# A change to a kernel

A Trainium2 kernel in raw Bass. Each change is traced through the code before it is run; then its result is given, and at the end why.

## The inputs

From the reference program:

~~~python
D_MODEL = 1024
BATCH = 1
SEQ = 256
DEPTH = 2
PLE_DIM = 256
N_NORMS = 6
EPS = 1e-6
D_RNN = 1024
N_RNN_BLOCKS = 16
RNN_BLOCK = D_RNN // N_RNN_BLOCKS
CONV_WIDTH = 4
LRU_C = 8.0
N_DIFF_HEADS = 8
DIFF_HEAD_DIM = 64
DIFF_V_DIM = 2 * DIFF_HEAD_DIM
D_QK = N_DIFF_HEADS * 2 * DIFF_HEAD_DIM
D_ATTN = N_DIFF_HEADS * DIFF_V_DIM
ROPE_THETA = 10000.0
Q_BLOCK = 128
D_FF = 3584
N_EXPERTS = 8
TOP_K = 2
N_DENSE_LAYERS = (DEPTH + 1) // 2
N_MOE_LAYERS = DEPTH // 2
D_IN = 2 * D_RNN + 2 * D_QK + D_ATTN + 2 * D_MODEL
SPLIT_POINTS = (D_RNN, 2 * D_RNN, 2 * D_RNN + D_QK, 2 * D_RNN + 2 * D_QK,
                2 * D_RNN + 2 * D_QK + D_ATTN, 2 * D_RNN + 2 * D_QK + D_ATTN + D_MODEL)
kernel_name = 'hybrid_rglru_diffattn_moe_block'
~~~

The reference program's inputs, by name, type and shape:

~~~text
x: float32 [1, 256, 1024]
p: float32 [2, 1, 256, 256]
positions: int32 [1, 256]
norm_g: float32 [2, 6, 1024]
w_in: float32 [2, 1024, 7168]
conv_w: float32 [2, 4, 1024]
conv_b: float32 [2, 1024]
lru_wa: float32 [2, 16, 64, 64]
lru_ba: float32 [2, 1024]
lru_wx: float32 [2, 16, 64, 64]
lru_bx: float32 [2, 1024]
lru_lam: float32 [2, 1024]
diff_lambda: float32 [2, 4, 64]
subln_g: float32 [2, 128]
w_proj_a: float32 [2, 1024, 1024]
w_proj_b: float32 [2, 1024, 1024]
w_out: float32 [2, 1024, 1024]
ffn_w_gate: float32 [1, 1024, 3584]
ffn_w_up: float32 [1, 1024, 3584]
ffn_w_down: float32 [1, 3584, 1024]
router_w: float32 [1, 1024, 8]
moe_w_gate: float32 [1, 8, 1024, 3584]
moe_w_up: float32 [1, 8, 1024, 3584]
moe_w_down: float32 [1, 8, 3584, 1024]
ple_w_proj: float32 [2, 256, 1024]
ple_w_gate: float32 [2, 1024, 1024]
~~~

## The kernel

This version passes the check below. Parts that the changes do not touch are left out, as marked.

~~~python
import math
from contextlib import ExitStack
import numpy as np
import concourse.bass as bass
from concourse import mybir
ALU = mybir.AluOpType
ACT = mybir.ActivationFunctionType
AX = mybir.AxisListType
F32 = mybir.dt.float32
F32R = mybir.dt.float32r
I32 = mybir.dt.int32
P = 128
D = 1024
# ... lines 14 to 56 left out
def bass_hybrid_rglru_diffattn_moe(nc, x, p, positions, norm_g, w_in, conv_w, conv_b, lru_wa, lru_ba, lru_wx,
# ... lines 58 to 61 left out
    with ctx:
# ... lines 63 to 87 left out
        SPLAM = keep("SPLAM", [P, DEPTH * KT])
        GSUB = keep("GSUB", [P, DEPTH])
# ... lines 90 to 111 left out
        HHL = at("HHL", a0, [P, 2, KT, SEQ], F32R)
        HH, HL = HHL[:, 0], HHL[:, 1]
# ... lines 114 to 131 left out
        Q = at("Q", o_q, [P, KT, SEQ])
        K = at("K", o_q + 8 * KB, [P, KT, SEQ])
        SGB = at("SGB", o_q + 8 * KB, [P, BLK, D])
        V = at("V", o_q + 16 * KB, [P, BLK, D])
        o_sga = o_q + 24 * KB
        SGA = at("SGA", o_sga, [P, BLK, D])
# ... lines 138 to 147 left out
        YBH, YBL = HH, HL
# ... lines 149 to 157 left out
        ZG = (at("ZG0", o_q + 4 * KB, [P, D]), at("ZG1", a1 + 60 * KB, [P, D]), at("ZG2", o_q + 12 * KB, [P, D]),
              at("ZG3", o_q + 4 * KB, [P, D]), at("ZG4", a0 + 52 * KB, [P, D]), at("ZG5", o_q + 12 * KB, [P, D]))
        ZGB = {2: at("ZGB2", o_q + 16 * KB, [P, D]), 5: at("ZGB5", o_sga, [P, D])}
# ... lines 161 to 179 left out
        S = at("S", o_m + 2 * KB, [P, SEQ])
# ... lines 181 to 186 left out
        WNOW = at("WNOW", o_l + 160, [P, 1])
# ... lines 188 to 209 left out
        BZ, DZ, RZ, BX, DX, RC = range(6)
        LAST = STAT[:, 20:21]
        HALVED = STAT[:, 21:23]
# ... lines 213 to 215 left out
        B = [ctx.enter_context(nc.psum_tensor(f"bank{i}", [P, 512], F32)) for i in range(8)]
# ... lines 217 to 295 left out
        s_hf = sem("s_hf")
        s_hh = sem("s_hh")
        s_hl = sem("s_hl")
# ... lines 299 to 344 left out
        m_t = sem("m_t")
        m_th = sem("m_th")
        m_tl = sem("m_tl")
        s_out = sem("s_out")
        def eva(layer, u):
            return 12 * layer + (u + 1 if u < 2 else u - 3)
        def evd(layer, u):
            return 8 * layer + (u - 1 if u < 6 else u - 11)
        def by_tokens(c):
            return c < 2 or 14 <= c < 16 or 20 <= c < 36
        def unit(c, blk):
            return c - c % 2 + blk
        def unit_bank(u):
            return u % 3
        def column_half(c):
            return c // 2 % 2 if c >= 20 else c // 14
        def first_block(layer, c):
            return 10 * layer + (c // 14 if c < 16 else (c - 20) // 2 + 2) + 1
        def rows(w):
            return w.rearrange("(k p) n -> p k n", p=P)
        def straight(bank):
            return bank[:, :].rearrange("p (n a) -> p a n", a=2)
        def by_halves(row):
            return row.rearrange("p (a n) -> p a n", a=2)
        def half(h):
            return slice(512 * h, 512 * h + 512)
        def order(n, b, h):
            return 2 * b + h + 1 if n in (1, 4) else 2 * h + b + 1
        def zcount(n, b, h):
            return 4 * n + order(n, b, h)
        def xcount(n, b, h):
            return 4 * n + 2 * b + h + 1
        def pcount(n, b, h):
# ... lines 378 to 385 stand in the diff
        ROOTS = (0, 2, 4, 5)
        LG, RANK, O1, O2, W1, W2, RK, CNT, TMP = range(9)
        def rt(n):
            return RT[:, n, :, :]
        def rt1(n):
            return RT[:, n, :, 0:1]
        over, count, zero = RT[:, CNT, 0, :], RT[:, CNT, 1, :], RT[:, TMP, 0, :]
        Z_BANK = ((4, 5), (6, 7))
        FIRST_FFN = ((0, 1), (2, 4))
        RING_FFN = ((0, 1), (6, 7), (2, 3))
        M_BANK = ((6, 7), (3, 5))
        PP_BANK = ((0, 4), (1, 5))
        PP_LAST = (5, 0)
        T_BANK = (((4, 6), (5, 7)), ((2, 3), (2, 3)), ((2, 3), (2, 3)), ((6, 7), (2, 3)), ((2, 3), (2, 3)),
                  ((6, 7), (2, 3)))
        TURN_BANK = (3, 7)
        @block.sync
        def _(sp):
            def load(b, jobs, src, k):
                if isinstance(jobs, int) and b + FFN * jobs < RAW:
                    pass
                else:
                    sp.wait_ge(s_lo, 2 * (b - RAW + 1) + 2 * FFN * jobs)
                sp.dma_start(raw[b % RAW][:, :].rearrange("p (k n) -> p k n", k=k), src).then_inc(s_w[b % RAW], 16)
            def mixer(layer):
                b = BASE[layer]
                wi = rows(w_in[layer])
                for c in range(28):
                    if layer == 0 and c == 1:
                        sp.wait_ge(s_ld1, 16 * N_LD1)
                    if layer == 0 and c == 2:
                        sp.dma_start(DL[:, :, :],
                                     diff_lambda.rearrange("l j d -> (l j) d").partition_broadcast(P)).then_inc(s_ld2, 16)
# ... lines 419 to 485 left out
        def _(pool):
# ... lines 487 to 535 left out
            def gain_row(dst, layer, n, s):
                pool.dma_start(dst[:, :], norm_g[layer, n:n + 1].partition_broadcast(P)[:, 0, :]).then_inc(s, 16)
# ... lines 538 to 596 left out
            def chosen():
# ... lines 598 to 600 left out
                link(g.tensor_tensor(rt(W2), rt(O2), rt(O1), ALU.subtract))
# ... lines 602 to 606 left out
            def places():
# ... lines 608 to 612 left out
                link(g.tensor_tensor(shift, count, index, ALU.subtract))
# ... lines 614 to 682 left out
            for b in range(BLK):
                for c, dst in enumerate((FACC, FTWO)):
                    pool.indirect_dma_start(dst[:, b, :], None, y_rows[:, :],
# ... lines 686 to 694 left out
        def _(act):
# ... lines 696 to 702 left out
            def load(dst, src, s):
                act.dma_start(dst, src).then_inc(s, 16)
# ... lines 705 to 713 left out
            def hi(b, jobs=0, parts=range(2)):
                act.wait_ge(s_w[b % RAW], 16 * (b // RAW + 1) + 16 * (FFN // RAW) * jobs)
                for e in parts:
# ... lines 717 to 719 left out
                    nc.scalar.activation(whi[b % SPL][:, r], raw[b % RAW][:, r], ACT.Copy).then_inc(s_hi, 1)
            def gcol(layer, n, t):
                i = (layer * N_NORMS + n) * KT + t
                return V1[:, i:i + 1]
# ... lines 724 to 736 left out
                elif n == 1:
                    if (b, h) == (1, 1):
                        act.wait_ge(s_pe, 2 * (FFN0 + FFN))
                    else:
                        act.wait_ge(s_z, 3 + 2 * b + h)
                    square(B[Z_BANK[b][h]][:, :], ssz(b, h), s_zq)
                else:
                    act.wait_ge(s_zp, pcount(n, b, h))
                    src = FACC if n == 4 else Z[n // 3]
                    square(src[:, b, part(0) if n != 4 and (b, h) == (1, 1) else half(h)], ssz(b, h), s_zq)
            def root_z(n, b):
                act.wait_ge(s_zb, 2 * n + b + 1)
                halved = n in (2, 5) and b == 1
                if halved:
                    act.wait_ge(s_zd, n // 3 + 1)
                else:
                    act.wait_ge(s_zq, zcount(n, b, 1))
                nc.scalar.activation(stat(DZ, b), LAST[:, 0:1] if halved else ssz(b, 1), ACT.Sqrt, bias=stat(BZ, b),
                                     scale=1.0 / D).then_inc(s_zs, 1)
            def square_x(m, b):
                for h in range(2):
                    if m:
                        act.wait_ge(s_xn, xcount(m - 1, b, h))
                    else:
                        act.wait_ge(s_ldx[b], 16)
                    square(X[:, b, half(h)], ssx(b, h), s_xq)
            def root_x(m, b):
                act.wait_ge(s_xb, 2 * m + b + 1)
                act.wait_ge(s_xq, 4 * m + 2 * b + 2)
                nc.scalar.activation(stat(DX, b), ssx(b, 1), ACT.Sqrt, bias=stat(BX, b),
                                     scale=1.0 / D).then_inc(s_xs, 1)
            def gained(m, b, h, dst, s):
                layer, n = m // 3, 2 * (m % 3)
                act.wait_ge(s_tp, tcount(m, b, h))
# ... lines 771 to 779 stand in the diff
                square_x(0, b)
            for b in range(BLK):
                root_x(0, b)
            hi(0)
            act.wait_ge(s_r0, 1)
            act.wait_ge(s_sgn, 4)
            nc.scalar.activation(SIN[:, :], TT[:, 0, :], ACT.Sin, scale=SGN[:, 0:1]).then_inc(s_r1, 1)
            nc.scalar.activation(COS[:, :], TT[:, 1, :], ACT.Sin).then_inc(s_r1, 1)
            act.wait_ge(s_tq, 1)
            nc.scalar.activation(V1[:, :], B[3][:, 0:98], ACT.Copy).then_inc(s_tc, 1)
            nc.scalar.activation(V2[:, :], B[3][:, 128:256], ACT.Copy).then_inc(s_tc, 1)
            act.wait_ge(s_tc, 2)
            high(0, 0, 0)
            high(0, 0, 1)
            hi(1)
            high(0, 1, 0)
            high(0, 1, 1)
            hi(2)
            def constants():
                act.wait_ge(s_c0, 1)
                nc.scalar.activation(SM[:, 0:16], SM[:, 16:32], ACT.Exp).then_inc(s_c1, 1)
                nc.scalar.activation(SM[:, 64:68], SM[:, 68:72], ACT.Exp).then_inc(s_c1, 1)
                for n in range(2):
                    act.wait_ge(s_tq, 2 + n)
                    nc.scalar.activation(PF[:, n, :, :], B[4 + n][:, :].rearrange("p (t s) -> p t s", t=2),
                                         ACT.Copy).then_inc(s_tc, 1)
            tables = [0]
            def table(f):
                if tables[0]:
                    act.wait_ge(s_tb, tables[0])
                tables[0] += 1
                nc.scalar.activation(JUNK[:, :], EPSC[:, :], f).then_inc(s_tb, 1)
            def pair(t, i):
# ... lines 813 to 817 left out
            def by_blocks(dst):
                return dst.rearrange("p t (a n) -> p t a n", a=2)
            def gate_functions(layer, j):
                for t in (2 * j, 2 * j + 1):
                    act.wait_ge(s_gt, KT * layer + t + 1)
                    bank = B[3 if t % 2 == 0 else 7]
                    col = layer * KT + t
                    link(nc.scalar.activation(T2[:, t, :], bank[:, 0:SEQ], ACT.Sigmoid, bias=V2[:, 80 + col:81 + col]))
                    nc.scalar.activation(IG[:, t, :], bank[:, SEQ:], ACT.Sigmoid, bias=V2[:, 96 + col:97 + col])
                    if layer == 0 and t == 0:
                        act.wait_ge(s_c2, 1)
                    nc.scalar.activation(TH[:, t, :], T2[:, t, :], ACT.Tanh,
                                         scale=SPLAM[:, col:col + 1]).then_inc(s_ga, 1)
            def decays(layer, g):
                for t in range(4 * g, 4 * g + 4):
                    col = layer * KT + t
                    ins = nc.scalar.activation(T2[:, t, :], T2[:, t, :], ACT.Exp, scale=SPNEG[:, col:col + 1])
                ins.then_inc(s_al, 1)
            def evict(layer, c, blk):
# ... lines 837 to 842 left out
                if c < 16:
                    act.wait_ge(s_rc, 6 * layer + 2)
                    nc.scalar.activation(by_halves(V[:, blk, half(h)]), src, ACT.Copy,
                                         scale=stat(RC, blk)).then_inc(s_eva, 1)
                else:
# ... lines 848 to 852 left out
                    dst = SGA if c < 24 else SGB
                    nc.scalar.activation(by_halves(dst[:, blk, half(h)]), src, ACT.Tanh,
                                         scale=HALVED[:, blk:blk + 1]).then_inc(s_tg, 1)
            def merged_high(layer, h, blk):
                act.wait_ge(s_mt, 4 * layer + 2 * h + blk + 1)
                nc.scalar.activation(YAH[:, 4 * h:4 * h + 4, P * blk:P * blk + P],
                                     B[M_BANK[h][blk]][:, :].rearrange("p (t s) -> p t s", t=4), ACT.Copy,
                                     scale=0.5).then_inc(s_mh, 1)
            def mixer(layer):
                b = BASE[layer]
                for c in range(MIX - 4):
# ... lines 864 to 868 left out
                    if 0 <= h < HEADS:
# ... lines 870 to 873 left out
                        nc.scalar.activation(WT[:, h % 2, :], B[6][:, 0:384], ACT.Copy).then_inc(s_wc, 1)
                    h = c - 19
                    if 0 <= h < HEADS:
# ... lines 877 to 880 left out
                        nc.scalar.activation(OALL[:, h, :, :], B[7][:, 0:SEQ].rearrange("p (a n) -> p a n", a=2),
                                             ACT.Copy)
# ... lines 883 to 890 left out
                    if 6 <= c < 14:
# ... lines 892 to 895 left out
                        nc.scalar.activation(by_blocks(QT[:, i % 3, :, :]), in_order(c % 3),
                                             ACT.Copy).then_inc(s_eva, 1)
# ... lines 898 to 900 left out
                    elif c == 25:
                        act.wait_ge(s_y, layer + 1)
                        nc.scalar.activation(YAH[:, :, :], GEL[:, :, :], ACT.Copy).then_inc(s_yh, 1)
# ... lines 904 to 912 left out
                    if 0 <= h < HEADS:
# ... lines 914 to 916 left out
                        for m in range(2):
                            nc.scalar.activation(sc[:, P * m:P * m + P], sc[:, P * m:P * m + P], ACT.Exp,
                                                 bias=AMX[:, q, m:m + 1], scale=HD ** -0.5,
                                                 accum_out=ASUM[:, q, m:m + 1])
                        for m in range(2):
                            r = sc[:, SEQ * (m + 1):SEQ * (m + 2)]
                            ins = nc.scalar.activation(r, r, ACT.Exp, bias=AMX[:, q, 2 + m:3 + m], scale=HD ** -0.5,
                                                       accum_out=ASUM[:, q, 2 + m:3 + m])
                        ins.then_inc(s_ex, 1)
                    if c == 27:
                        act.wait_ge(s_oc, HEADS * (layer + 1))
                        nc.scalar.activation(HSD[:, :], HSQ[:, :], ACT.Sqrt, bias=EPSC[:, 0:1],
                                             scale=1.0 / P).then_inc(s_os, 1)
                    if c in (29, 30):
                        g = c - 29
                        act.wait_ge(s_ot, 2 * layer + g + 1)
                        for i in (2 * g, 2 * g + 1):
                            ins = nc.scalar.activation(YBH[:, 2 * i:2 * i + 2, :], bank2(4 + i), ACT.Copy,
                                                       scale=GSUB[:, layer:layer + 1])
# ... lines 936 to 942 left out
            def split_p(layer):
                nc.scalar.activation(PHI[:, :, :], PF[:, layer, :, :], ACT.Copy).then_inc(s_ph, 1)
            def embed(layer, b, h):
# ... lines 946 to 949 left out
                nc.scalar.activation(by_halves(PP[layer][:, b, half(h)]), straight(B[PP_BANK[b][h]]),
                                     ACT.Copy).then_inc(s_pp, 1)
            def gate_part(layer, jobs, q):
# ... lines 953 to 957 left out
                nc.scalar.activation(Z[layer][:, 1, part(q)], B[PP_LAST[q]][:, 0:256], ACT.Sigmoid,
                                     scale=stat(RC, 1)).then_inc(s_pg, 1)
            def gate(layer, jobs, b, h):
# ... lines 961 to 966 left out
                nc.scalar.activation(by_halves(Z[layer][:, b, half(h)]), straight(B[PP_BANK[b][h]]), ACT.Sigmoid,
                                     scale=stat(RC, b)).then_inc(s_pg, 1)
# ... lines 969 to 989 left out
            def dense(s, b, it):
                for n in range(2):
                    nb = b + n + SPL
                    act.wait_ge(s_w[nb % RAW], 16 * (nb // RAW + 1) + 32 * it)
                    for e in range(2):
                        act.wait_ge(s_pe, 2 * (b + n) + e + 1 + 24 * it)
                        r = slice(HC * e, HC * e + HC)
                        nc.scalar.activation(whi[nb % SPL][:, r], raw[nb % RAW][:, r], ACT.Copy).then_inc(s_hi, 1)
# ... lines 998 to 1001 left out
                nc.scalar.activation(FH[:, bass.ds(2 * s, 2), :] if not isinstance(s, int) else pair(FH, s),
                                     FA[:, q, :].rearrange("p (t s) -> p t s", t=2), ACT.Copy).then_inc(f_h, 1)
# ... lines 1004 to 1060 left out
            gained(4, 0, 0, HF, s_hf)
            gained(4, 0, 1, HF, s_hf)
# ... lines 1063 to 1065 left out
            gained(4, 1, 0, HF, s_hf)
            gained(4, 1, 1, HF, s_hf)
# ... lines 1068 to 1074 left out
            def first_high(u):
                act.wait_ge(r_t, u + 1)
                nc.scalar.activation(XGH[:, 4 * u:4 * u + 4, :],
                                     B[TURN_BANK[u]][:, :].rearrange("p (t s) -> p t s", t=4),
                                     ACT.Copy).then_inc(m_gh, 1)
# ... lines 1080 to 1090 left out
            def job(j, last):
                nc.scalar.activation(JUNK[:, :], EPSC[:, :], ACT.Silu)
                for c in range(FFN):
                    if c == FFN - 1:
# ... lines 1095 to 1097 left out
                        for h in range(2):
                            nc.scalar.activation(by_halves(Y[:, half(h)]), straight(B[4 + h]), ACT.Copy,
                                                 scale=WNOW[:, 0:1]).then_inc(m_y, 1)
# ... lines 1101 to 1107 left out
                    if c - 1 in TURN_M:
                        f = TURN_M.index(c - 1)
                        act.wait_ge(m_t, 7 * j + f + 1)
                        nc.scalar.activation(ATH[:, 4 * f:4 * f + 4, :], B[6][:, :].rearrange("p (t s) -> p t s", t=4),
                                             ACT.Copy).then_inc(m_th, 1)
                    if c in TURN_X:
                        u = TURN_X.index(c)
                        act.wait_ge(m_g, 2 * j + u + 1)
                        nc.scalar.activation(XGH[:, 4 * u:4 * u + 4, :],
                                             B[7][:, :].rearrange("p (t s) -> p t s", t=4), ACT.Copy).then_inc(m_gh, 1)
# ... lines 1118 to 1144 left out
            gate_part(1, jobs, 0)
            square_z(5, 0, 1)
            square_z(5, 1, 1)
            gate_part(1, jobs, 1)
            table(ACT.Sqrt)
            root_z(5, 0)
            root_z(5, 1)
        @block.vector
        def _(dve):
            chain = [0]
            def mark(ins):
                chain[0] += 1
                ins.then_inc(s_dc, 1)
                return chain[0]
            def link(ins):
                dve.wait_ge(s_dc, mark(ins))
            v = nc.vector
            def pair(t, i):
                return t[:, 2 * i:2 * i + 2, :]
            def bank2(n):
                return B[n][:, :].rearrange("p (t s) -> p t s", t=2)
            def lo(b, jobs=0):
                for e in range(2):
                    lo_half(b, e, jobs)
            def lo_half(b, e, jobs=0):
                dve.wait_ge(s_hi, 2 * b + e + 1 + 2 * FFN * jobs)
                r = slice(HC * e, HC * e + HC)
                v.tensor_tensor(wlo[b % SPL][:, r], raw[b % RAW][:, r], whi[b % SPL][:, r].bitcast(F32),
                                ALU.subtract).then_inc(s_lo, 1)
            for s, n in ((f_g, 2), (f_a, 2), (m_a, 2), (m_tl, 1)):
                dve.sem_inc(s, n)
            def gcol(layer, n, t):
                i = (layer * N_NORMS + n) * KT + t
# ... lines 1178 to 1191 stand in the diff
            by_power = [0, 0]
            def mean_z(n, b):
                dve.wait_ge(s_zq, zcount(n, b, 0))
                link(v.tensor_scalar(stat(BZ, b), ssz(b, 0), 1.0 / D, EPS, ALU.mult, ALU.add))
                dve.wait_ge(s_zq, zcount(n, b, 1))
                return v.scalar_tensor_tensor(out=stat(BZ, b), in0=ssz(b, 1), scalar=1.0 / D, in1=stat(BZ, b),
                                              op0=ALU.mult, op1=ALU.add)
            def bias_last(n):
                if n == 5:
                    mean_z(n, 1).then_inc(s_zb, 1)
                else:
                    by_power[1] = mark(mean_z(n, 1))
            def mean_last(n):
                dve.wait_ge(s_zd, n // 3 + 1)
                dve.wait_ge(s_dc, by_power[1])
                v.scalar_tensor_tensor(out=stat(BZ, 1), in0=LAST[:, 0:1], scalar=1.0 / D, in1=stat(BZ, 1),
                                       op0=ALU.mult, op1=ALU.add).then_inc(s_zb, 1)
            def mean_x(m, b):
                dve.wait_ge(s_xq, 4 * m + 2 * b + 1)
                link(v.tensor_scalar(stat(BX, b), ssx(b, 0), 1.0 / D, EPS, ALU.mult, ALU.add))
                dve.wait_ge(s_xq, 4 * m + 2 * b + 2)
                v.scalar_tensor_tensor(out=stat(BX, b), in0=ssx(b, 1), scalar=1.0 / D, in1=stat(BX, b), op0=ALU.mult,
                                       op1=ALU.add).then_inc(s_xb, 1)
            def bias_x(m, b):
                dve.wait_ge(s_xq, 4 * m + 2 * b + 1)
                v.tensor_scalar(stat(BX, b), ssx(b, 0), 1.0 / D, EPS, ALU.mult, ALU.add).then_inc(s_xb, 1)
            def inverse_x(m, b):
                dve.wait_ge(s_xs, 2 * ROOTS.index(m) + b + 1)
                v.reciprocal(stat(RC, b), stat(DX, b)).then_inc(s_rc, 1)
            def inverse_row(i, bank):
                dve.wait_ge(s_rt, i)
                link(v.tensor_copy(RINV[:, :], B[bank][:, 0:SEQ]))
            last_g = [[0, 0], [0, 0]]
            def gain_z(n, b, h):
# ... lines 1226 to 1232 left out
                dst = ZGB[n] if b == 1 and n in ZGB else ZG[n]
                if b == 1 and n not in ZGB:
                    dve.wait_ge(s_xn, xcount(n, 0, h))
                last_g[b][h] = mark(v.tensor_tensor(by_halves(dst[:, half(h)]), src, by_halves(GROW[n][:, half(h)]),
# ... lines 1237 to 1250 left out
            def scaled(dst, n):
                src = B[n][:, :].rearrange("p (t n a) -> p t a n", t=2, a=2)
                return v.tensor_tensor(dst.rearrange("p t (a n) -> p t a n", a=2), src,
# ... lines 1254 to 1297 left out
            def rotate(layer, i):
                n = 8 * layer + i
                dst = pair(Q, i) if i < 4 else pair(K, i - 4)
# ... lines 1301 to 1304 left out
                link(v.tensor_tensor(dst, QT[:, i % 3, :, :], cos, ALU.mult))
                v.tensor_tensor(dst, dst, turned, ALU.add).then_inc(s_qr, 1)
# ... lines 1307 to 1337 left out
            def split_heads(layer, g):
                dve.wait_ge(s_ybh, 2 * layer + g + 1)
                for i in (2 * g, 2 * g + 1):
                    ins = v.scalar_tensor_tensor(out=YBL[:, 2 * i:2 * i + 2, :], in0=bank2(4 + i),
                                                 scalar=GSUB[:, layer:layer + 1],
                                                 in1=YBH[:, 2 * i:2 * i + 2, :].bitcast(F32), op0=ALU.mult,
                                                 op1=ALU.subtract)
                ins.then_inc(s_yb, 1)
            def constants():
                dve.wait_ge(s_c1, 2)
                for layer in range(DEPTH):
                    init = 0.8 - 0.6 * math.exp(-0.3 * layer)
                    link(v.tensor_tensor(NLAM[:, layer:layer + 1], SM[:, 65 + 2 * layer:66 + 2 * layer],
                                         SM[:, 64 + 2 * layer:65 + 2 * layer], ALU.subtract))
# ... lines 1352 to 1379 left out
            def merged_low(layer, h, blk):
                dve.wait_ge(s_mh, 4 * layer + 2 * h + blk + 1)
                r = (slice(None), slice(4 * h, 4 * h + 4), slice(P * blk, P * blk + P))
                v.scalar_tensor_tensor(out=YAL[r[0], r[1], r[2]],
                                       in0=B[M_BANK[h][blk]][:, :].rearrange("p (t s) -> p t s", t=4), scalar=0.5,
                                       in1=YAH[r[0], r[1], r[2]].bitcast(F32), op0=ALU.mult,
                                       op1=ALU.subtract).then_inc(s_ml, 1)
            def mixer(layer):
                b = BASE[layer]
                for c in range(MIX - 4):
# ... lines 1390 to 1423 left out
                    if c == 26:
                        dve.wait_ge(s_wt, HEADS * (layer + 1))
                        dve.wait_ge(s_yh, layer + 1)
                        v.tensor_tensor(YAL[:, :, :], GEL[:, :, :], YAH[:, :, :].bitcast(F32),
                                        ALU.subtract).then_inc(s_ya, 1)
# ... lines 1429 to 1450 left out
            def split_p(layer):
                dve.wait_ge(s_ph, layer + 1)
                v.tensor_tensor(PLO[:, :, :], PF[:, layer, :, :], PHI[:, :, :].bitcast(F32),
                                ALU.subtract).then_inc(s_pl, 1)
# ... lines 1455 to 1535 left out
            def dense(s, b, it):
                q = (b - FFN0) // 2 % 2
                fs, fa = (t[:, q, :].rearrange("p (t s) -> p t s", t=2) for t in (FS, FA))
                for n in range(2):
                    nb = b + n + SPL
                    for e in range(2):
                        dve.wait_ge(s_hi, 2 * nb + e + 1 + 24 * it)
                        r = slice(HC * e, HC * e + HC)
                        v.tensor_tensor(wlo[nb % SPL][:, r], raw[nb % RAW][:, r], whi[nb % SPL][:, r].bitcast(F32),
                                        ALU.subtract).then_inc(s_lo, 1)
# ... lines 1546 to 1549 left out
                    else:
                        for t, bank in enumerate(RING_FFN[(b - FFN0 + n) % 3]):
                            out = (FA if n else FS)[:, q, SEQ * t:SEQ * t + SEQ]
                            ins = v.tensor_reduce(out.rearrange("p (a n) -> p a n", a=2),
                                                  B[bank][:, :].rearrange("p (h n a) -> p a n h", h=2, a=2), AX.X,
# ... lines 1555 to 1567 left out
                v.tensor_tensor(FL[:, to, :], fa, FH[:, to, :].bitcast(F32), ALU.subtract).then_inc(f_l, 1)
# ... lines 1569 to 1681 left out
            def first_low(u):
                dve.wait_ge(m_gh, u + 1)
                v.tensor_tensor(XGL[:, 4 * u:4 * u + 4, :],
                                B[TURN_BANK[u]][:, :].rearrange("p (t s) -> p t s", t=4),
                                XGH[:, 4 * u:4 * u + 4, :].bitcast(F32), ALU.subtract).then_inc(m_gl, 1)
# ... lines 1687 to 1692 left out
            def job(j, last):
                for c in range(FFN):
# ... lines 1695 to 1711 left out
                    if c - 1 in TURN_M:
                        f = TURN_M.index(c - 1)
                        dve.wait_ge(m_th, 7 * j + f + 1)
                        v.tensor_tensor(ATL[:, 4 * f:4 * f + 4, :], B[6][:, :].rearrange("p (t s) -> p t s", t=4),
                                        ATH[:, 4 * f:4 * f + 4, :].bitcast(F32), ALU.subtract).then_inc(m_tl, 1)
                    if c in TURN_X:
                        u = TURN_X.index(c)
                        dve.wait_ge(m_gh, 2 * j + 2 + u + 1)
                        v.tensor_tensor(XGL[:, 4 * u:4 * u + 4, :], B[7][:, :].rearrange("p (t s) -> p t s", t=4),
                                        XGH[:, 4 * u:4 * u + 4, :].bitcast(F32), ALU.subtract).then_inc(m_gl, 1)
# ... lines 1722 to 1771 left out
        def _(pe):
# ... lines 1773 to 1775 left out
            def three_turned(dst, w, x, sl_w, sl_x, start, stop):
                wh, wl = w[0][sl_w], w[1][sl_w]
                xh, xl = x[0][sl_x], x[1][sl_x]
                for n, (a, b) in enumerate(((xh, wh), (xh, wl), (xl, wh))):
                    ins = mm(dst, a, turns(b), start=start and n == 0, stop=stop and n == 2, skip_group_check=True)
                return ins
            def three(dst, w, x, sl_w, sl_x, weights_stay, start, stop):
                wh, wl = w[0][sl_w], w[1][sl_w]
                xh, xl = x[0][sl_x], x[1][sl_x]
                if not weights_stay and dst.shape[-1] == 512:
                    return three_turned(dst, w, x, sl_w, sl_x, start, stop)
# ... lines 1787 to 1789 left out
                for n, (a, b) in enumerate(terms):
                    ins = mm(dst, a, b, start=start and n == 0, stop=stop and n == 2, skip_group_check=True)
                return ins
            A = slice(None)
            def wslot(b):
                return whi[b % SPL], wlo[b % SPL]
            def split(b, e, jobs=0, turns=0):
                pe.wait_ge(s_lo, 2 * b + e + 1 + 2 * FFN * jobs + 24 * turns)
            def chunk8(b, x, bank, ready=None, jobs=0, turns=0):
                for k in range(KT):
                    if k % 4 == 0:
                        split(b, k // 4, jobs, turns)
                    if ready:
                        ready(k)
                    for t in range(2):
                        ins = three(B[bank][:, SEQ * t:SEQ * t + SEQ], wslot(b), x,
                                    (A, slice(256 * k + P * t, 256 * k + P * t + P)), (A, k, A), True,
                                    k == 0 and t == 0, k == KT - 1)
                    if k % 4 == 3:
                        ins.then_inc(s_pe, 1)
            def chunk8_joined(b, banks, it):
                for k in range(KT):
                    if k % 4 == 0:
                        split(b, k // 4, 0, it)
                    for t in range(2):
                        cols = slice(256 * k + P * t, 256 * k + P * t + P)
                        mm(B[banks[t]][:, :], whi[b % SPL][:, cols], HHL[:, :, k, :].rearrange("p h (a n) -> p h n a", a=2),
                           start=k == 0, stop=False, skip_group_check=True)
                        ins = mm(B[banks[t]][:, 0:SEQ], wlo[b % SPL][:, cols], turns(HH[:, k, :]), start=False,
                                 stop=k == KT - 1, skip_group_check=True)
                    if k % 4 == 3:
                        ins.then_inc(s_pe, 1)
            def chunk8_first(b, m, bank, jobs=0):
                out = [B[bank][:, SEQ * t:SEQ * t + SEQ] for t in range(2)]
# ... lines 1824 to 1831 stand in the diff
                           skip_group_check=True)
# ... lines 1833 to 1840 stand in the diff
                                 skip_group_check=True)
                    if k % 4 == 3:
                        ins.then_inc(s_pe, 1)
            def tokens8(b, x, blk, k0, bank, release, ready=None, jobs=0, middle=None):
                for k in range(4):
                    if k % 2 == 0:
                        split(b, k // 2, jobs)
                    if ready:
                        ready(k0 + k)
                    ins = three(B[bank][:, :], wslot(b), x, (A, half(k)), (A, k0 + k, slice(P * blk, P * blk + P)),
                                False, k0 + k == 0, k0 + k == KT - 1)
                    if release and k % 2 == 1:
                        ins.then_inc(s_pe, 1)
                    if middle and k == 1:
                        middle()
# ... lines 1856 to 1863 stand in the diff
                       stop=False, skip_group_check=True)
                    mm(B[bank][:, :], HH[:, 4 * h + k, x], turns(wlo[b % SPL][:, half(k)]), start=False, stop=False,
# ... lines 1866 to 1873 stand in the diff
                        ins.then_inc(s_pe, 1)
                return ins
            def turn_x(m, b, h, free=None):
                if m:
                    pe.wait_ge(s_xn, xcount(m - 1, b, h))
# ... lines 1879 to 1887 stand in the diff
                                              IDENT[:, :])
                ins.then_inc(s_tp, 1)
            def idle_work(bank, n):
                for _ in range(n):
                    mm(B[bank][:, 0:SEQ], ONES[:, :], COS[:, :], start=True, stop=True)
            def inverse_row(m, bank):
                pe.wait_ge(s_rc, 2 * m + 2)
                for b in range(BLK):
                    ins = nc.tensor.transpose(B[bank][:, P * b:P * b + P], stat(RC, b).to_broadcast([P, P]),
                                              IDENT[:, :])
                ins.then_inc(s_rt, 1)
            pe.wait_ge(s_pool, 11)
            for b in range(BLK):
                for h in range(2):
                    turn_x(0, b, h)
            pe.wait_ge(s_ld1, 16 * N_LD1)
            nc.tensor.transpose(B[3][:, 0:98], R1[:, :], IDENT[0:98, 0:98])
            nc.tensor.transpose(B[3][:, 128:256], R2[:, :], IDENT[:, :]).then_inc(s_tq, 1)
            for _ in range(30):
                mm(B[0][:, 0:P], ONES[:, :], ONES[:, :], start=True, stop=True)
            def turn_p():
                pe.wait_ge(s_ld2, 16 * N_LD2)
                for layer in range(DEPTH):
                    for k in range(PKT):
                        for b in range(BLK):
                            ins = nc.tensor.transpose(B[4 + layer][:, SEQ * k + P * b:SEQ * k + P * b + P],
                                                      PT[:, BLK * layer + b, P * k:P * k + P], IDENT[:, :])
                    ins.then_inc(s_tq, 1)
            def gate_products(layer, t):
                n = KT * layer + t
                if t % 2 == 0:
                    pe.wait_ge(s_u, 4 * layer + t // 2 + 1)
                if t == 0:
# ... lines 1921 to 1923 left out
                bank = B[3 if t % 2 == 0 else 7]
                for kind in range(2):
                    ins = mm(bank[:, SEQ * kind:SEQ * kind + SEQ], BD[:, kind, t, :], U[:, t, :],
# ... lines 1927 to 1962 left out
                   skip_group_check=True).then_inc(s_o, 1)
            def turn_heads(layer, g):
                pe.wait_ge(s_yf, 2 * layer + g + 1)
                for i in range(8 * g, 8 * g + 8):
                    ins = nc.tensor.transpose(B[4 + i // 4][:, P * (i % 4):P * (i % 4) + P], OALL[:, i // 2, i % 2, :],
                                              IDENT[:, :])
                ins.then_inc(s_ot, 1)
            def evicted(layer, u):
                if u < 2 or 6 <= u < 16:
                    pe.wait_ge(s_eva, eva(layer, u))
                elif u < 20:
                    pe.wait_ge(s_evd, evd(layer, u))
                elif u < 28:
                    pe.wait_ge(s_tg, 8 * layer + u - 19)
                else:
                    pe.wait_ge(s_pv, 8 * layer + u - 27)
            def token_chunk(layer, c):
                x = (HH, HL) if c < 28 else (YAH, YAL) if c < 32 else (YBH, YBL)
                if c == 28:
                    pe.wait_ge(s_ya, layer + 1)
                elif c in (32, 33):
                    pe.wait_ge(s_yb, 2 * layer + c - 31)
                for blk in range(BLK):
                    u = unit(c, blk)
                    if c % 2 == 0:
                        evicted(layer, u - 3)
                    ins = tokens8(BASE[layer] + c, x, blk, 4 * (c % 2), unit_bank(u), blk == 1)
                    if c % 2 == 1 and blk == 0:
                        ins.then_inc(s_b0, 1)
            def values_first(layer):
                b, m = BASE[layer], 3 * layer
                for blk in range(BLK):
                    x = slice(P * blk, P * blk + P)
# ... lines 1996 to 2003 stand in the diff
                                mm(B[blk][:, :], HH[:, 4 * n + k, x], turns(w[(b + n) % SPL][:, half(k)]),
                                   start=n == 0 and k == 0 and w is whi, stop=False, skip_group_check=True)
                            if layer and (blk, n, k) == (0, 1, 1):
# ... lines 2007 to 2014 stand in the diff
                                ins.then_inc(s_pe, 1)
                    if blk == 0:
                        ins.then_inc(s_b0, 1)
            def turn_merged(layer, h, blk):
                pe.wait_ge(s_m, 4 * layer + 2 * h + blk + 1)
                for i in range(4):
                    t = 4 * h + i
                    ins = nc.tensor.transpose(B[M_BANK[h][blk]][:, P * i:P * i + P], SGB[:, blk, P * t:P * t + P],
                                              IDENT[:, :])
                ins.then_inc(s_mt, 1)
            def mixer(layer):
                b = BASE[layer]
                for c in range(MIX - 4):
                    bank = c % 3
                    if c == 0:
                        values_first(layer)
                    elif c >= 2 and by_tokens(c):
                        token_chunk(layer, c)
                    elif c >= 2:
                        if c >= 3:
                            evicted(layer, c - 3)
                        chunk8(b + c, (HH, HL), bank,
                               (lambda k: inverse_row(3 * layer, 3) if k == 4 else None) if c == 2 else None)
                    if c == 1 and layer == 0:
                        turn_p()
                    if 4 <= c < 8:
                        gate_products(layer, 2 * (c - 4))
                        gate_products(layer, 2 * (c - 4) + 1)
                    if c == 7:
                        for k in range(2):
                            nc.tensor.transpose(B[4][:, P * k:P * k + P], X[:, 0, P * k:P * k + P], IDENT[:, :])
                    if 16 <= c < 24:
                        scores(layer, c - 16)
                    if 18 <= c < 26:
                        turn(layer, c - 18)
                    if 19 <= c < 27:
                        values(layer, c - 19)
                    if c in (28, 29):
                        turn_heads(layer, c - 28)
                    if c == 34:
                        turn_merged(layer, 0, 0)
                        turn_merged(layer, 0, 1)
                    if c == 35:
                        turn_merged(layer, 1, 0)
            def merge_out(layer):
                b, m, y = BASE[layer] + 36, 3 * layer + 1, (YAH, YAL)
                pe.wait_ge(s_ml, 4 * layer + 1)
                tokens8(b, y, 0, 0, Z_BANK[0][0], False)
                turn_merged(layer, 1, 1)
                pe.wait_ge(s_ml, 4 * layer + 3)
                tokens8(b + 1, y, 0, 4, Z_BANK[0][0], False).then_inc(s_z, 1)
                tokens8(b, y, 1, 0, Z_BANK[1][0], True)
                pe.wait_ge(s_ml, 4 * layer + 4)
                tokens8(b + 1, y, 1, 4, Z_BANK[1][0], True)
                tokens8(b + 2, y, 0, 0, Z_BANK[0][1], False)
                tokens8(b + 3, y, 0, 4, Z_BANK[0][1], False).then_inc(s_z, 1)
                tokens8(b + 2, y, 1, 0, Z_BANK[1][1], True)
                turn_x(m, 0, 0)
# ... lines 2073 to 2080 stand in the diff
                    ins.then_inc(r_lg, 1)
            def embed(layer):
                b = (PP0, PLEP1)[layer]
                pe.wait_ge(s_pl, layer + 1)
                for blk in range(BLK):
                    for h in range(2):
                        last = (blk, h) == (1, 1)
                        for k in range(PKT):
                            split(b, k)
                            ins = three(B[PP_BANK[blk][h]][:, :], wslot(b), (PHI, PLO),
                                        (A, slice(D * k + 512 * h, D * k + 512 * h + 512)),
                                        (A, k, slice(P * blk, P * blk + P)), False, k == 0, k == PKT - 1)
                            if last:
                                ins.then_inc(s_pe, 1)
                        if not last:
                            ins.then_inc(s_pz, 1)
                        if (blk, h) == (0, 1):
                            turn_x(3 * layer + 1, 1, 0)
                            if layer:
                                turn_x(4, 1, 1)
                                logits(0)
                                logits(1)
                        if (blk, h, layer) == (1, 0, 0):
                            turn_x(1, 1, 1)
            def embed_gates(b, jobs, layer):
                m = 3 * layer + 2
                tokens8_first(b, m, 0, 0, PP_BANK[0][0], False, jobs)
                tokens8_first(b + 1, m, 0, 1, PP_BANK[0][0], False, jobs, lambda: turn_x(m, 1, 0)).then_inc(s_z, 1)
                turn_x(m, 1, 1)
                tokens8_first(b, m, 1, 0, PP_BANK[1][0], True, jobs)
                tokens8_first(b + 1, m, 1, 1, PP_BANK[1][0], True, jobs)
                tokens8(b + 2, (HH, HL), 0, 0, PP_BANK[0][1], False, None, jobs)
                tokens8(b + 3, (HH, HL), 0, 4, PP_BANK[0][1], False, None, jobs).then_inc(s_z, 1)
                for q in range(2):
                    if q:
                        pe.wait_ge(s_pg, 5 * layer + 1)
                    for k in range(KT):
                        if k % 2 == 0:
                            split(b + 2 + k // 4, k % 4 // 2, jobs)
                        ins = three(B[PP_LAST[q]][:, 0:256], wslot(b + 2 + k // 4), (HH, HL),
# ... lines 2121 to 2131 left out
            def dense(s, b, it):
                for n in range(2):
                    if isinstance(s, int):
# ... lines 2135 to 2137 left out
                        else:
                            chunk8(b + n, (HH, HL), FIRST_FFN[s][n], scales if s == 0 else None)
# ... lines 2140 to 2207 left out
            def scatter(i, bank):
                mm(B[bank][:, :], S[:, P * (i // 2):P * (i // 2) + P], Y[:, half(i % 2)], start=True,
# ... lines 2210 to 2216 left out
            with pe.Fori(0, jobs) as j:
                for c in range(FFN):
# ... lines 2219 to 2234 left out
                    elif c < GU:
                        f, part = c // 4, c % 4
                        bank = 2 * (f % 2) + part // 2
                        if part % 2 == 0:
                            pe.wait_ge(m_a if part else m_s, 7 * j + (f + 1 if f else 2))
                        for k in range(4):
# ... lines 2241 to 2243 left out
                            ins = three_turned(B[bank][:, :], wslot(b), (XGH, XGL), (A, slice(512 * k, 512 * k + 512)),
# ... lines 2245 to 2313 left out
~~~

## The check

Each version is built for the chip and then run in the instruction-level simulator with its race detector on. The run must end, and the outputs must be finite and agree with the reference within bounds. A version can fail by a data race, a semaphore race, a deadlock, NaN or inf, wrong values, a read of memory that it has not written, or a refusal by the build. The simulator fills memory that was never written with NaN and refuses most reads of bytes that still belong to an earlier tile.

## Change 1, to the kernel above

~~~diff
--- before.py
+++ after.py
@@ -378,8 +378,8 @@
             return {2: 0, 4: 5, 5: 9}[n] + order(n, b, h)
         def part(q):
             return slice(512 + 256 * q, 768 + 256 * q)
-        def hcount(m, b, h):
-            return 4 * (m if m < 4 else m - 1) + 2 * b + h + 1
+        def hcount(m, b, t):
+            return 16 * (m if m < 4 else m - 1) + 8 * b + t + 1
         def tcount(m, b, h):
             return 4 * m + 2 * b + h + 1
         block = ctx.enter_context(nc.Block())
@@ -771,9 +771,8 @@
                 bank = B[T_BANK[m][b][h]]
                 for i in range(4):
                     t = 4 * h + i
-                    ins = nc.scalar.activation(dst[:, t, P * b:P * b + P], bank[:, P * i:P * i + P], ACT.Copy,
-                                               scale=gcol(layer, n, t))
-                ins.then_inc(s, 1)
+                    nc.scalar.activation(dst[:, t, P * b:P * b + P], bank[:, P * i:P * i + P], ACT.Copy,
+                                         scale=gcol(layer, n, t)).then_inc(s, 1)
             def high(m, b, h):
                 gained(m, b, h, HH, s_hh)
             for b in range(BLK):
@@ -1178,14 +1177,13 @@
                 return V1[:, i:i + 1]
             def rest(m, b, h):
                 layer, n = m // 3, 2 * (m % 3)
-                dve.wait_ge(s_hh, hcount(m, b, h))
+                dve.wait_ge(s_hh, hcount(m, b, 4 * h + 3))
                 bank = B[T_BANK[m][b][h]]
                 for i in range(4):
                     t = 4 * h + i
-                    ins = v.scalar_tensor_tensor(out=HL[:, t, P * b:P * b + P], in0=bank[:, P * i:P * i + P],
-                                                 scalar=gcol(layer, n, t), in1=HH[:, t, P * b:P * b + P].bitcast(F32),
-                                                 op0=ALU.mult, op1=ALU.subtract)
-                ins.then_inc(s_hl, 1)
+                    v.scalar_tensor_tensor(out=HL[:, t, P * b:P * b + P], in0=bank[:, P * i:P * i + P],
+                                           scalar=gcol(layer, n, t), in1=HH[:, t, P * b:P * b + P].bitcast(F32),
+                                           op0=ALU.mult, op1=ALU.subtract).then_inc(s_hl, 1)
             def bias_z(n, b):
                 dve.wait_ge(s_zq, zcount(n, b, 0))
                 v.tensor_scalar(stat(BZ, b), ssz(b, 0), 1.0 / D, EPS, ALU.mult, ALU.add).then_inc(s_zb, 1)
@@ -1824,8 +1822,7 @@
                 for k in range(KT):
                     if k % 4 == 0:
                         split(b, k // 4, jobs)
-                    if k % 4 == 0:
-                        pe.wait_ge(s_hh, hcount(m, 1, k // 4))
+                    pe.wait_ge(s_hh, hcount(m, 1, k))
                     for t in range(2):
                         cols = slice(256 * k + P * t, 256 * k + P * t + P)
                         mm(out[t], whi[b % SPL][:, cols], turns(HH[:, k, :]), start=k == 0 and t == 0, stop=False,
@@ -1833,8 +1830,7 @@
                         mm(out[t], wlo[b % SPL][:, cols], turns(HH[:, k, :]), start=False, stop=False,
                            skip_group_check=True)
                 for k in range(KT):
-                    if k % 4 == 0:
-                        pe.wait_ge(s_hl, hcount(m, 1, k // 4))
+                    pe.wait_ge(s_hl, hcount(m, 1, k))
                     for t in range(2):
                         cols = slice(256 * k + P * t, 256 * k + P * t + P)
                         ins = mm(out[t], whi[b % SPL][:, cols], turns(HL[:, k, :]), start=False, stop=k == KT - 1,
@@ -1856,8 +1852,8 @@
                 return ins
             def tokens8_first(b, m, blk, h, bank, release, jobs, middle=None):
                 x = slice(P * blk, P * blk + P)
-                pe.wait_ge(s_hh, hcount(m, blk, h))
                 for k in range(4):
+                    pe.wait_ge(s_hh, hcount(m, blk, 4 * h + k))
                     if k % 2 == 0:
                         split(b, k // 2, jobs)
                     mm(B[bank][:, :], HH[:, 4 * h + k, x], turns(whi[b % SPL][:, half(k)]), start=k + h == 0,
@@ -1866,8 +1862,8 @@
                        skip_group_check=True)
                     if middle and k == 1:
                         middle()
-                pe.wait_ge(s_hl, hcount(m, blk, h))
                 for k in range(4):
+                    pe.wait_ge(s_hl, hcount(m, blk, 4 * h + k))
                     ins = mm(B[bank][:, :], HL[:, 4 * h + k, x], turns(whi[b % SPL][:, half(k)]), start=False,
                              stop=h == 1 and k == 3, skip_group_check=True)
                     if release and k % 2 == 1:
@@ -1879,9 +1875,9 @@
                 else:
                     pe.wait_ge(s_ldx[b], 16)
                 if m in (1, 2) and b == 1:
-                    pe.wait_ge(s_hl, hcount(m, 0, h))
+                    pe.wait_ge(s_hl, hcount(m, 0, 4 * h + 3))
                 if m == 4 and b == 1:
-                    pe.wait_ge(s_hf, h + 1)
+                    pe.wait_ge(s_hf, 4 * h + 4)
                 for i in range(4):
                     t = 4 * h + i
                     ins = nc.tensor.transpose(B[T_BANK[m][b][h]][:, P * i:P * i + P], X[:, b, P * t:P * t + P],
@@ -1996,8 +1992,8 @@
                     if layer and blk == 0:
                         pe.wait_ge(s_pg, 5 * layer)
                     for n in range(2):
-                        pe.wait_ge(s_hh, hcount(m, blk, n))
                         for k in range(4):
+                            pe.wait_ge(s_hh, hcount(m, blk, 4 * n + k))
                             if k % 2 == 0:
                                 split(b + n, k // 2)
                             for w in (whi, wlo):
@@ -2007,8 +2003,8 @@
                                 turn_x(m, 1, 0)
                                 turn_x(m, 1, 1)
                     for n in range(2):
-                        pe.wait_ge(s_hl, hcount(m, blk, n))
                         for k in range(4):
+                            pe.wait_ge(s_hl, hcount(m, blk, 4 * n + k))
                             ins = mm(B[blk][:, :], HL[:, 4 * n + k, x], turns(whi[(b + n) % SPL][:, half(k)]), start=False,
                                      stop=n == 1 and k == 3, skip_group_check=True)
                             if blk == 1 and k % 2 == 1:
@@ -2073,8 +2069,7 @@
                 tokens8(b + 3, y, 1, 4, Z_BANK[1][1], True, middle=lambda: turn_x(m, 0, 1))
             def logits(b):
                 for k in range(KT):
-                    if k % 4 == 0:
-                        pe.wait_ge(s_hf, 2 * b + k // 4 + 1)
+                    pe.wait_ge(s_hf, 8 * b + k + 1)
                     ins = mm(B[6][:, EXPERTS * b:EXPERTS * b + EXPERTS], HF[:, k, P * b:P * b + P], RW[:, k, :],
                              start=k == 0 and b == 0, stop=k == KT - 1, skip_group_check=True)
                 if b:
~~~

### Trace

1. The diff, in order.
 - `hcount(m, b, t)` now counts single tiles: 16 per norm m, 8 per block, 1 per t.
 - `gained`: each of the four ACT copies into HH or HF increments s_hh or s_hf.
 - `rest`: DVE waits for `4 * h + 3` on s_hh, and each of its four writes to HL increments s_hl.
 - `chunk8_first`: PE waits on s_hh per k, then on s_hl per k (block 1).
 - `tokens8_first`: the same per k, with index `4 * h + k`.
 - `turn_x`: s_hl wait becomes `hcount(m, 0, 4 * h + 3)`, s_hf wait becomes `4 * h + 4`.
 - `values_first`: waits on s_hh and s_hl moved inside k, index `4 * n + k`.
 - `logits`: s_hf wait `8 * b + k + 1` at each k.

2. The numbering. `gained(0,0,0)` does t=0..3 and raises s_hh to 4; (0,0,1) to 8; (0,1,0) to 12; (0,1,1) to 16. `hcount(0,0,0)`=1, `hcount(0,0,7)`=8, `hcount(0,1,0)`=9, `hcount(0,1,7)`=16. For m=1, block 0, t=0: 17. For m=3: 49 to 64. m=4 writes HF on s_hf and skips s_hh, so m=5 maps to 4: 65 to 80. The old formula gave 4 per norm with the same skip, so each old value v becomes 4v at the end of a half: old hcount(1,1,1)=8, new hcount(1,1,7)=32. The numbering is consistent provided that every increment of these semaphores goes through the two bodies altered. `high` calls `gained`, and the printed s_hf calls do too.

3. Can a count of n be met by a different set of increments? s_hh comes only from ACT in the printed lines, s_hl only from DVE, s_hf only from ACT. The Trainium skill's PSUM page states that the ScalarE and VectorE queues are strict FIFO and that an update attached to an engine instruction fires on its completion. The n-th increment is therefore the n-th tile. The earlier form put one increment after four writes; the new one marks each write itself, so no element is left uncovered.

4. `rest` for m=1, b=0, h=1: the wait is `hcount(1,0,7)`=24, the last copy of that half. DVE reads bank T_BANK[1][0][1]=3 only once ACT has finished all four reads of it. Would DVE and ACT meet in one bank? ACT's next half, b=1 h=0, uses bank 2, and it waits at `tcount(m, b, h)` for a transpose. DVE's reads of bank 3 start after ACT's last read of it. No collision arises, because DVE's wait was not made finer.

5. `turn_x`, m=1, b=1, h=0: PE overwrites bank 2, last read by `rest(1,0,0)`. The wait is `hcount(1,0,3)`=20, which is the fourth DVE instruction of that half. For h=1: `hcount(1,0,7)`=24, bank 3. For h=1 a value of 21 would have been a collision; the `+ 3` avoids it. For m=4, b=1: bank 2 was read by `gained(4,0,0,HF,s_hf)`, whose end is s_hf=4, and the wait is `4 * 0 + 4`. For h=1 it is 8. Both match.

6. `chunk8_first`: PE reads `HH[:, k, :]`, both blocks. The wait is `hcount(m, 1, k)`. With m=1 and k=0 it is 25: all of block 0 (24) plus tile 0 of block 1. At k=3, 28; at k=7, 32. The read of tile k never precedes its copy. The second loop reads `HL[:, k, :]` under s_hl 25, 28, 32, with DVE's matching order (0,0), (0,1), (1,0), (1,1) assumed by both the old and the new count. After k=7 all of HL is ordered before any later plain `chunk8` on (HH, HL), so those remain covered.

7. `tokens8_first`, m=2, blk 0, h=0: reads `HH[:, k, 0:128]` after s_hh 33, 34, 35, 36; `HL` after s_hl 33..36. With h=1: 37..40. With blk 1, h=0: 41..44, x = columns 128 to 255; h=1 ends at 48. Every tile read has its own number. The three-term order and the `start=k + h == 0` flag are unchanged, so bank PP_BANK[0][0]=0 starts once, at k=0, h=0.

8. Does `middle` lose an order? In the second call, after k==1, `turn_x(m, 1, 0)` runs when PE has seen only s_hh=38, where formerly it had seen the whole half. For m=2 that transpose writes bank 2, and ACT may still be reading tiles 6 and 7 from T_BANK[2][0][1]=3. These are different banks. Bank 2 itself is guarded by s_hl 36, already waited for at the end of the first call. For m=5, block 0 uses banks 6 and 7 and block 1 uses banks 2 and 3, so the unfinished copies read bank 7 while PE writes 2. Earlier ACT work is still ordered, since tile 5's completion follows it in FIFO. This closes.

9. `values_first` in layer 1, m=3: `(blk, n, k) == (0, 1, 1)` runs `turn_x(m, 1, 0)` and `turn_x(m, 1, 1)`, into banks 2 and 3. At that point s_hh is known to be `hcount(3,0,5)`=54 and tiles 6 and 7 may still be read from bank 7. Banks 2 and 3 were last used as transposes by m=2, block 1, whose DVE reads ended at s_hl=48, waited for in the last `tokens8_first` of layer 0. No order needed here rested on tiles 6 or 7. The outputs B[0] and B[1] lie apart from T_BANK[0] = 4,6,5,7 and from T_BANK[3]. Middle trip blk=1, n=1, k=2 waits for `hcount(3,1,6)`=63. Last trip 64.

10. `turn_p` writes banks 4 and 5 after `values_first(0)`. It follows s_hl=16, so the DVE reads of banks 4 to 7 are finished.

11. `logits(0)`: k=0 waits s_hf 1, k=7 waits 8; `logits(1)`: 9 to 16. HF order is `gained(4,0,0)`, (4,0,1), (4,1,0), (4,1,1): tiles 1..16 in that order. Each `HF[:, k, P * b:P * b + P]` read has its own increment. Bank 6 is not in T_BANK[4] = (2,3), so the earlier matmuls do not meet ACT's reads.

12. Deadlock: can finer waits block something new? At each place in the PE program the new target is at most the old requirement in tiles, and is met by the same ACT and DVE instructions. The order of s_hh against `split` is kept: in `chunk8_first` split comes first, in the other two s_hh comes first at k=0. At k=2 a second s_hh wait precedes split, but that target was already required at k=0 before. ACT and DVE gained no waits. No cycle can be added.

13. Overwrites of HH and HL: their guards lie on the PE release side (s_pe, s_b0, s_tp), which the diff leaves alone. Legality: an increment per ACT or DVE instruction is the same form used elsewhere; no operand changed. Peak value is 80.

14. What is not printed: further users of `hcount`, s_hh, s_hl or s_hf could stand in omitted lines with old constants. None is visible. Every printed use was converted, the fixed offsets in `turn_x` included.

15. Weighing. The riskiest places are the transposes inside `middle` and `values_first`, now issued before ACT has finished the half; the distinct T_BANK entries and `pe.wait_ge(s_hl, hcount(m, 0, 4 * h + 3))` close them. No printed line gives a failure, so the forecast is that this version passes with the same arithmetic.

Verdict before the run: it passes the check (chance of passing: 91 in 100).

### Result

The version passed the check. It also gave the right result on a Trainium2 chip.

## Why change 1 passed

A near version failed with a data race:

~~~text
PsumBankConflict: PSUM bank conflict (core 0): DVE READ(bank4) and the earlier Activation READ(bank4) both use PSUM bank 4, partitions 0-31, and nothing orders them: the earlier instruction is Activation instruction #23 and engine DVE is only synchronized with Activation instructions through #20.
Prior Instruction I-1800 : ACT Activation out=[dt.float32r@HHL_91_set+768:[[4096, 128], [1, 128]]] in=[dt.float32@bank4_set+384:[[512, 128], [1, 128]], 0, dt.float32@V1_71_set+3:[[98, 128], [1, 1]], 0] func=ActivationFunctionType.Copy  update:S[s_hh]++1
[cut]
~~~

From that version to this one:

~~~diff
--- before.py
+++ after.py
@@ -1178,8 +1178,8 @@
             def rest(m, b, h):
                 layer, n = m // 3, 2 * (m % 3)
+                dve.wait_ge(s_hh, hcount(m, b, 4 * h + 3))
                 bank = B[T_BANK[m][b][h]]
                 for i in range(4):
                     t = 4 * h + i
-                    dve.wait_ge(s_hh, hcount(m, b, t))
                     v.scalar_tensor_tensor(out=HL[:, t, P * b:P * b + P], in0=bank[:, P * i:P * i + P],
                                            scalar=gcol(layer, n, t), in1=HH[:, t, P * b:P * b + P].bitcast(F32),
~~~

The place that could most easily break is `rest`. Its DVE reads share a bank with the four ACT copies of `gained`: both use `T_BANK[m][b][h]`. The line `dve.wait_ge(s_hh, hcount(m, b, 4 * h + 3))`, ahead of the loop, holds DVE until ACT's fourth copy from that bank is complete.

The rule comes from the Trainium skill's PSUM page: two engines may not touch one bank and quadrant at once, two reads and disjoint columns included. The message enforces the same rule, so ordering each tile's data is not enough.

The near version instead waited `hcount(m, b, t)` per tile. The message's prior instruction reads `bank4` at +384 and writes `HHL` at +768, which is tile 3 of `gained(0,0,0)`. It is Activation #23, and DVE was ordered only through #20, three copies earlier, so tile 0. The DVE instruction is cut off; it is likely the first read of `rest(0,0,0)`, after a wait for 1. The passing line waits for `hcount(0,0,3)` = 4.

PE's waits could be made finer because PE reads `HH` and `HL` there, in SBUF. In `turn_x`, where PE writes the bank, the wait is still for the half's last tile. This version passed on the chip; the near version on a chip is not run.

The trace in hindsight. Step 4 decided it: it tests ACT against DVE in one bank and closes on "DVE's wait was not made finer", the very line the near version lacked. Step 5 rightly adds the end-of-half waits in `turn_x`. Recounted: 20, 24, 38, 54, 63 and 80 all hold. Step 15 ranks the early transposes as riskiest, though the near failure lies in `rest`.

Step 6 assumed the order of the `rest` calls, step 13 the overwrite guards and step 14 the absence of old constants; those lines are left out, of the guards only some. The pass settles that the simulator found no fault there.

To carry over. When one semaphore increment per PSUM bank is split into one per tile, a consumer reading the tiles from SBUF may wait per tile. An engine touching the same bank and quadrant must still wait for the producer's last access there, reads included.
